# A change to a kernel

A Trainium2 kernel in Tile. Each change is traced through the code before it is run; then its result is given, and at the end why.

## The inputs

From the reference program:

~~~python
D_MODEL = 2048
BATCH = 1
SEQ = 256
DEPTH = 2
DEC_BATCH = 1
DEC_SEQ = 32
PAST_LEN = 256
CHUNK = 64
N_AB_LAYERS = (DEPTH + 1) // 2
N_ATT_LAYERS = DEPTH // 2
RMS_EPS = 1e-6
MIX_WIDTH = D_MODEL
H_RET = 4
DV_RET = MIX_WIDTH // 2 // H_RET
DK_RET = DV_RET
H_GLA = 4
DV_GLA = MIX_WIDTH // 2 // H_GLA
DK_GLA = DV_GLA // 2
GLA_GATE_RANK = 16
GLA_GATE_TAU = 16.0
ROPE_BASE = 10000.0
AB_SPLIT = (H_RET * DK_RET, H_RET * DK_RET, H_RET * DV_RET, H_RET * DV_RET,
            H_GLA * DK_GLA, H_GLA * DK_GLA, H_GLA * DV_GLA, H_GLA * DV_GLA, GLA_GATE_RANK)
AB_IN_WIDTH = 2 * H_RET * DK_RET + 2 * H_RET * DV_RET + 2 * H_GLA * DK_GLA + 2 * H_GLA * DV_GLA + GLA_GATE_RANK
H_ATT = 16
DH_ATT = MIX_WIDTH // H_ATT
LEFT_CHUNKS = 8
MAX_REL = 256
NEG_INF = -1e30
D_FF = 5632
CONV_W = 3
kernel_name = "hybrid_streaming_retention_gla_chunkattn_convffn_step"
~~~

The reference program's inputs, by name, type and shape:

~~~text
x_prompt: float32 [1, 256, 2048]
x_sample: float32 [1, 32, 2048]
state_ret: float32 [1, 1, 4, 256, 256]
state_gla: float32 [1, 1, 4, 128, 256]
cache_attn_k: float32 [1, 1, 256, 16, 128]
cache_attn_v: float32 [1, 1, 256, 16, 128]
state_ffn_conv: float32 [2, 1, 2, 5632]
norm_mix_g: float32 [2, 2048]
w_in_ab: float32 [1, 2048, 7184]
gla_gate_w2: float32 [1, 16, 512]
gla_gate_b: float32 [1, 512]
ret_norm_g: float32 [1, 256]
gla_norm_g: float32 [1, 256]
w_out_ab: float32 [1, 2048, 2048]
w_qkv_att: float32 [1, 2048, 6144]
rel_bias_att: float32 [1, 16, 513]
w_out_att: float32 [1, 2048, 2048]
norm_ffn_g: float32 [2, 2048]
w_ffn_up: float32 [2, 2048, 11264]
ffn_conv_w: float32 [2, 3, 5632]
ffn_conv_b: float32 [2, 5632]
w_ffn_down: float32 [2, 5632, 2048]
norm_final_g: float32 [2048]
~~~

## The kernel

This version passes the check below.

~~~python
import numpy as np
import concourse.bass as bass
from concourse import mybir
F32 = mybir.dt.float32
F32R = mybir.dt.float32r
U32 = mybir.dt.uint32
AF = mybir.ActivationFunctionType
ALU = mybir.AluOpType
PSUM = bass.MemoryType.PSUM
P = 128
D = 2048
KD = D // P
TP = 256
TS = 32
T = TP + TS
FF = 5632
NF = FF // P
HALF = NF // 2
EPS = 1e-6
H_RET = 4
H_GLA = 4
H_ATT = 16
RANK = 16
WCH = 8
LEVELS = (128, 64, 32, 16, 8, 4, 2)
RELW = 2 * 256 + 1 + TS
NEG = -1e30
QA, KA, VA, GA, QB, KB, VB, GB = 0, 8, 16, 24, 32, 36, 40, 48
class Trunk:
    def __init__(self, tc, a, ctx):
        self.tc, self.nc, self.a = tc, tc.nc, a
        pool = lambda name, bufs, **kw: ctx.enter_context(tc.tile_pool(name=name, bufs=bufs, **kw))
        self.cp = pool("const", 1)
        self.wp = pool("wts", 4)
        self.sp = pool("small", 2)
        self.acc_ps = pool("acc", 4, space=PSUM)
        self.mm_ps = pool("mm", 4, space=PSUM)
    def const(self, name, shape, dt=F32, src=None, eng=None):
        t = self.cp.tile(shape, dt, name=name, tag=name)
        if src is not None:
            (eng or self.nc.gpsimd).dma_start(t, src)
        return t
    def weights(self, src, n, lo=False):
        nc = self.nc
        w = self.wp.tile([P, WCH, P], F32, name="w", tag="w", bufs=4)[:, :n, :]
        h = self.wp.tile([P, WCH, P], F32R, name="wh", tag="wh", bufs=3)[:, :n, :]
        l = self.wp.tile([P, WCH, P], F32R, name="wl", tag="wl", bufs=3)[:, :n, :]
        nc.sync.dma_start(w, src)
        nc.scalar.copy(h, w)
        nc.vector.tensor_tensor(l, w, h.bitcast(F32), op=ALU.subtract)
        return h, l
    def project(self, src, xh, xl, nk, k0=0, chunks=None, part=None, ps=None):
        if ps is None:
            ps = self.acc_ps.tile([P, 512], F32, name="acc", tag="acc")[:, :T]
        chunks = chunks or range(0, nk, WCH)
        for c in chunks if part is None else chunks[part : part + 1]:
            n = min(WCH, nk - c)
            h, l = self.weights(src[:, k0 + c : k0 + c + n, :], n)
            for j in range(n):
                first, last = c == chunks[0] and j == 0, c == chunks[-1] and j == n - 1
                self.passes(ps, h[:, j, :], l[:, j, :], xh[c + j], xl[c + j], first, last)
        return ps
    def input_product(self, w):
        return self.project(w, self.xh, self.xl, KD)
    def passes(self, ps, h, l, xh, xl, first, last):
        nc = self.nc
        nc.tensor.matmul(ps, lhsT=h, rhs=xh, start=first, stop=False)
        nc.tensor.matmul(ps, lhsT=h, rhs=xl, start=False, stop=False)
        nc.tensor.matmul(ps, lhsT=l, rhs=xh, start=False, stop=last)
    def first_project(self, src, x):
        nc = self.nc
        ps = self.acc_ps.tile([P, 512], F32, name="acc", tag="acc")[:, :T]
        for c in range(0, KD, WCH):
            cuts = (0, 2, 8) if c == 0 else (8, 12, 16)
            for i, j in zip(cuts, cuts[1:]):
                nc.sync.dma_start(x[:, i:j, :], self.a["xT"][:, i:j, :])
                if j == cuts[1]:
                    h, l = self.weights(src[:, c : c + WCH, :], WCH)
            for j in range(WCH):
                k = c + j
                self.gain_in(k, 0)
                self.passes(ps, h[:, j, :], l[:, j, :], self.xh[k], self.xl[k], k == 0, k == KD - 1)
        return ps
    def first_squares(self, x):
        nc, sq = self.nc, x
        for c in range(0, KD, 4):
            nc.scalar.activation(sq[:, c : c + 4, :], x[:, c : c + 4, :], AF.Square)
            if c:
                nc.vector.tensor_tensor(sq[:, 0:4, :], sq[:, 0:4, :], sq[:, c : c + 4, :], op=ALU.add)
        nc.vector.tensor_tensor(sq[:, 0:2, :], sq[:, 0:2, :], sq[:, 2:4, :], op=ALU.add)
        nc.vector.tensor_tensor(sq[:, 0, :], sq[:, 0, :], sq[:, 1, :], op=ALU.add)
        self.ssq = sq[:, 0, :]
    def mm(self):
        return self.mm_ps.tile([P, 512], F32, name="mm", tag="mm")
    def split(self, h, l, v):
        self.nc.scalar.copy(h, v)
        self.nc.vector.tensor_tensor(l, v, h.bitcast(F32), op=ALU.subtract)
    def rsqrt(self, out, ms_ps, inv_n, p=P, n=T, tag="rs"):
        nc = self.nc
        v = self.sp.tile([p, n], F32, name="rv", tag=tag + "v", bufs=1)
        s = self.sp.tile([p, n], F32, name="rsq", tag=tag + "s", bufs=1)
        y = self.sp.tile([p, n], F32, name="ry", tag=tag + "y", bufs=1)
        nc.vector.tensor_scalar(v, ms_ps, inv_n, EPS, op0=ALU.mult, op1=ALU.add)
        nc.scalar.activation(s, v, AF.Sqrt)
        nc.vector.reciprocal(y, s)
        nc.vector.tensor_tensor(s, y, y, op=ALU.mult)
        nc.vector.scalar_tensor_tensor(s, s, -0.5, v, op0=ALU.mult, op1=ALU.mult)
        nc.vector.scalar_tensor_tensor(out, s, 1.5, y, op0=ALU.add, op1=ALU.mult)
    def norm_in(self, k, n):
        self.gain_in(k, n)
        self.square_in(k)
    def gain_in(self, k, n):
        nc = self.nc
        g = self.gains[:, n, k : k + 1]
        nc.scalar.activation(self.xh[k], self.x[k], AF.Copy, scale=g)
        nc.vector.scalar_tensor_tensor(
            self.xl[k], self.x[k], g, self.xh[k].bitcast(F32), op0=ALU.mult, op1=ALU.subtract
        )
    def square_in(self, k, apart=False):
        nc = self.nc
        if apart:
            self.sq_last = self.sp.tile([P, T], F32, name="sql", tag="sq", bufs=2)
            nc.scalar.activation(self.sq_last, self.x[k], AF.Square)
        elif k == 0:
            self.ssq = self.sp.tile([P, T], F32, name="ssq", tag="ssq", bufs=2)
            nc.scalar.activation(self.ssq, self.x[k], AF.Square)
        else:
            sq = self.sp.tile([P, T], F32, name="sq", tag="sq", bufs=2)
            nc.scalar.activation(sq, self.x[k], AF.Square)
            nc.vector.tensor_tensor(self.ssq, self.ssq, sq, op=ALU.add)
    def norm_stat(self):
        nc = self.nc
        m = T // 3
        ps = self.mm()
        parts = [self.ssq] + ([self.sq_last] if self.sq_last is not None else [])
        for t in range(3):
            for i, x in enumerate(parts):
                nc.tensor.matmul(
                    ps[:m, t : t + 1], lhsT=x[:, t * m : (t + 1) * m], rhs=self.ones[:, :1],
                    start=i == 0, stop=i == len(parts) - 1,
                )
        r = self.sp.tile([m, 3], F32, name="rn", tag="rn", bufs=1)
        self.rsqrt(r, ps[:m, :3], 1.0 / D, m, 3, "rn")
        d = self.sp.tile([m, 3, m], F32, name="rd", tag="rd", bufs=1)
        for t in range(3):
            nc.vector.tensor_scalar(d[:, t, :], self.ident[:m, :m], r[:, t : t + 1], None, op0=ALU.mult)
        ps = self.mm()[:, :T]
        for t in range(3):
            nc.tensor.matmul(
                ps[:, t * m : (t + 1) * m], lhsT=self.ones[:m, :], rhs=d[:, t, :], start=True, stop=True
            )
        nc.scalar.copy(self.R, ps)
    def run(self, ctx):
        nc, a = self.nc, self.a
        self.xh = [self.const(f"xh{k}", [P, T], F32R) for k in range(KD)]
        self.xl = [self.const(f"xl{k}", [P, T], F32R) for k in range(KD)]
        self.R = self.const("R", [P, T])
        self.ones = self.const("ones", [P, P])
        nc.vector.memset(self.ones, 1.0)
        self.gains = self.const("gains", [P, 5, KD], F32, a["gains"], nc.scalar)
        self.sq_last = None
        with self.tc.tile_pool(name="in", bufs=1) as pool:
            sums = self.start(pool)
        bp = ctx.enter_context(self.tc.tile_pool(name="b", bufs=1))
        self.bh = [bp.tile([P, T], F32R, name=f"bh{k}", tag=f"bh{k}") for k in range(KD)]
        self.bl = [bp.tile([P, T], F32R, name=f"bl{k}", tag=f"bl{k}") for k in range(KD)]
        with self.tc.tile_pool(name="ab", bufs=1) as pool:
            self.ab_mixer(pool, *sums)
        with self.tc.tile_pool(name="x", bufs=1) as xp:
            x = xp.tile([P, KD, T], F32, name="x", tag="x")
            self.x = [x[:, k, :] for k in range(KD)]
            for k in range(0, KD, 4):
                nc.sync.dma_start(x[:, k : k + 4, :], a["xT"][:, k : k + 4, :])
            self.out_proj(a["w_out_ab"], 1, (WCH, 0))
            with self.tc.tile_pool(name="f0", bufs=2) as pool:
                self.ffn(pool, 0, 2)
            with self.tc.tile_pool(name="c", bufs=2) as pool:
                self.chain(
                    [self.att_head(pool, hd) for hd in range(H_ATT)],
                    lambda: self.out_start(a["w_out_att"], (0, WCH)),
                )
            self.out_proj(a["w_out_att"], 3, (0, WCH))
            with self.tc.tile_pool(name="f1", bufs=2) as pool:
                self.ffn(pool, 1, 4)
    def chain(self, heads, tail):
        next(heads[0])
        for i, h in enumerate(heads):
            next(h)
            if i + 1 < len(heads):
                next(heads[i + 1])
            else:
                tail()
            next(h, None)
    def out_start(self, w, chunks):
        self.started = [self.project(w[m], self.bh, self.bl, KD, chunks=chunks, part=0) for m in range(2)]
    def start(self, pool):
        nc, a = self.nc, self.a
        w = a["w_in"]
        x_in = self._one(pool, "x_in", [P, KD, T])
        wlo = self._one(pool, "wlo", [P, KD, RANK], a["w_lo"])
        self.x = [x_in[:, k, :] for k in range(KD)]
        k0 = self.first_project(w[KB], x_in)
        lo_ps = self.acc_ps.tile([P, 512], F32, name="acc", tag="acc")[:, :T]
        for c in range(0, KD, WCH):
            h = self.wp.tile([P, WCH, P], F32R, name="wh", tag="wh", bufs=3)
            nc.gpsimd.memset(h.bitcast(F32)[:, :, 2 * RANK :], 0.0)
            src = wlo[:, c : c + WCH, :]
            nc.scalar.copy(h[:, :, :RANK], src)
            nc.vector.tensor_tensor(
                h[:, :, RANK : 2 * RANK], src, h[:, :, :RANK].bitcast(F32), op=ALU.subtract
            )
            for j in range(WCH):
                k = c + j
                nc.tensor.matmul(lo_ps, lhsT=h[:, j, :], rhs=self.xh[k], start=k == 0, stop=False)
                nc.tensor.matmul(lo_ps, lhsT=h[:, j, :], rhs=self.xl[k], start=False, stop=k == KD - 1)
        q0 = self.input_product(w[QB])
        self.first_squares(x_in)
        self.ident = self.const("ident", [P, P], F32, a["ident"])
        self.norm_stat()
        return k0, q0, lo_ps
    def out_proj(self, w, n, chunks):
        for m in range(KD):
            if m < len(self.started):
                ps = self.project(w[m], self.bh, self.bl, KD, chunks=chunks, part=1, ps=self.started[m])
            else:
                ps = self.project(w[m], self.bh, self.bl, KD, chunks=chunks)
            self.nc.vector.tensor_tensor(self.x[m], self.x[m], ps, op=ALU.add)
            self.norm_in(m, n)
        self.norm_stat()
    def ffn(self, pool, layer, n):
        nc, a = self.nc, self.a
        convp = self._one(pool, "convp", [P, NF, 4], a["convp"][:, layer])
        hist = self._one(pool, "hist", [P, NF, 2], a["hist"][:, layer])
        conv_out = self._one(pool, "conv_out", [P, NF, 4])
        gps = [self._one(pool, f"gp{i}", [P, T + 4]) for i in range(3)]
        for gp in gps:
            nc.gpsimd.memset(gp[:, 0:2], 0.0)
        bh = self.bh + [self._one(pool, f"bh{k}", [P, T], None, F32R) for k in range(KD, HALF)]
        bl = self.bl + [self._one(pool, f"bl{k}", [P, T], None, F32R) for k in range(KD, HALF)]
        up, down = a["w_ffn_up"][layer], a["w_ffn_down"][layer]
        last = layer == 1
        for half in range(2):
            for fl in range(HALF):
                f = half * HALF + fl
                g = self.input_product(up[f])
                u = self.input_product(up[NF + f])
                gp = gps[f % 3]
                nc.gpsimd.tensor_copy(gp[:, TP + 2 : TP + 4], hist[:, f, :])
                nc.vector.tensor_tensor(gp[:, 2 : TP + 2], g[:, :TP], self.R[:, :TP], op=ALU.mult)
                nc.vector.tensor_tensor(gp[:, TP + 4 :], g[:, TP:], self.R[:, TP:], op=ALU.mult)
                nc.gpsimd.tensor_copy(conv_out[:, f, 0:2], gp[:, TP : TP + 2])
                nc.gpsimd.tensor_copy(conv_out[:, f, 2:4], gp[:, T + 2 : T + 4])
                cw = convp[:, f, :]
                W = T + 2
                gc = pool.tile([P, W], F32, name="gc", tag="gc")
                nc.vector.tensor_scalar(gc, gp[:, 0:W], cw[:, 0:1], cw[:, 3:4], op0=ALU.mult, op1=ALU.add)
                for w in (1, 2):
                    nc.vector.scalar_tensor_tensor(
                        gc, gp[:, w : w + W], cw[:, w : w + 1], gc, op0=ALU.mult, op1=ALU.add
                    )
                s = pool.tile([P, W], F32, name="sg", tag="sg")
                nc.scalar.activation(s, gc, AF.Silu)
                v = pool.tile([P, T], F32, name="v", tag="v")
                nc.vector.tensor_tensor(v, u, self.R, op=ALU.mult)
                nc.vector.tensor_tensor(v[:, :TP], v[:, :TP], s[:, :TP], op=ALU.mult)
                nc.vector.tensor_tensor(v[:, TP:], v[:, TP:], s[:, TP + 2 :], op=ALU.mult)
                self.split(bh[fl], bl[fl], v)
            if last and half == 1:
                nc.scalar.activation(self.R[:, :1], self.R[:, :1], AF.Sqrt)
            if half == 1:
                nc.gpsimd.dma_start(a["conv_out"][:, layer], conv_out)
            for m in range(KD):
                ps = self.project(down[m], bh, bl, HALF, half * HALF)
                nc.vector.tensor_tensor(self.x[m], self.x[m], ps, op=ALU.add)
                if half == 1:
                    if last:
                        self.square_in(m, m == KD - 1)
                        if m < KD - 1:
                            nc.scalar.activation(self.x[m], self.x[m], AF.Copy, scale=self.gains[:, n, m : m + 1])
                    else:
                        self.norm_in(m, n)
        self.norm_stat()
        if last:
            y = pool.tile([P, KD, T], F32, name="y", tag="y", bufs=1)
            cuts = (0, 2, 6, 11, 16)
            for i, j in zip(cuts, cuts[1:]):
                for k in range(i, j):
                    if k == KD - 1:
                        nc.vector.scalar_tensor_tensor(
                            y[:, k, :], self.x[k], self.gains[:, n, k : k + 1], self.R, op0=ALU.mult, op1=ALU.mult
                        )
                        continue
                    eng = nc.gpsimd if k % 3 == 1 else nc.vector
                    eng.tensor_tensor(y[:, k, :], self.x[k], self.R, op=ALU.mult)
                nc.sync.dma_start(a["yT"][:, i:j, :], y[:, i:j, :])
    def gate(self, pool, w, i):
        z = pool.tile([P, T], F32, name=f"gz{i}", tag=f"gz{i}", bufs=1)
        self.nc.vector.tensor_tensor(z, self.input_product(w), self.R, op=ALU.mult)
        return z
    def head_out(self, pool, o, gates, hd, g):
        nc = self.nc
        sq = pool.tile([P, T], F32, name="hsq", tag="hsq", bufs=1)
        sq2 = pool.tile([P, T], F32, name="hsq2", tag="hsq2", bufs=1)
        nc.scalar.activation(sq, o[0], AF.Square)
        nc.scalar.activation(sq2, o[1], AF.Square)
        nc.vector.tensor_tensor(sq, sq, sq2, op=ALU.add)
        ps = self.mm()[:, :T]
        nc.tensor.matmul(ps, lhsT=self.ones, rhs=sq, start=True, stop=True)
        rstd = pool.tile([P, T], F32, name="hr", tag="hr", bufs=2)
        self.rsqrt(rstd, ps, 1.0 / 256)
        for i in range(2):
            z = gates[i]
            nc.scalar.activation(z, z, AF.Silu)
            on = pool.tile([P, T], F32, name="on", tag="on", bufs=2)
            nc.vector.scalar_tensor_tensor(on, o[i], g[:, i : i + 1], rstd, op0=ALU.mult, op1=ALU.mult)
            nc.vector.tensor_tensor(on, on, z, op=ALU.mult)
            self.split(self.bh[2 * hd + i], self.bl[2 * hd + i], on)
    def to_tokens(self, pool, feats, name, width, scale=None, bufs=1):
        nc = self.nc
        out = pool.tile([P, 3, width], F32, name=name, tag=name, bufs=bufs)
        for t in range(3):
            n = P if t < 2 else TS
            ps = self.mm()
            for i, f in enumerate(feats):
                nc.tensor.transpose(ps[:n, i * P : (i + 1) * P], f[:, t * P : t * P + n], self.ident)
            if scale is None:
                nc.scalar.copy(out[:n, t, :], ps[:n, :width])
            else:
                nc.vector.tensor_scalar(out[:n, t, :], ps[:n, :width], scale[:n, t : t + 1], None, op0=ALU.mult)
        return out
    def scaled(self, pool, ps, name, scale=None, rev=False):
        nc = self.nc
        z = pool.tile([P, T], F32, name=name, tag=name)
        if scale is None:
            nc.vector.tensor_tensor(z[:, ::-1] if rev else z, ps, self.R, op=ALU.mult)
        else:
            nc.vector.scalar_tensor_tensor(z, ps, scale, self.R, op0=ALU.mult, op1=ALU.mult)
        return z
    def ab_mixer(self, pool, k0, q0, lo_ps):
        nc, a = self.nc, self.a
        w = a["w_in"]
        one = lambda name, shape, src=None, dt=F32: self._one(pool, name, shape, src, dt)
        la = [one("lah", [P, 3, 512], None, F32R), one("lal", [P, 3, 512], None, F32R)]
        lvl = one("lvl", [P, 9, P], None, F32R)
        for i, n in ((0, 8), (8, 1)):
            f = self.wp.tile([P, WCH, P], F32, name="w", tag="w", bufs=4)[:, :n, :]
            nc.sync.dma_start(f, a["lvl"][:, i : i + n, :])
            nc.scalar.copy(lvl[:, i : i + n, :], f)
        masks = one("masks", [P, 7, 64], a["masks"], U32)
        eyem = self.ident.bitcast(U32)
        w2 = one("w2", [2 * RANK + 1, 512], a["w2"])
        lo = one("lo", [2 * RANK + 1, T])
        nc.vector.memset(lo, 1.0)
        nc.vector.tensor_tensor(lo[: 2 * RANK], lo_ps[: 2 * RANK], self.R[: 2 * RANK], op=ALU.mult)
        hg = one("hg", [P, 2, 2], a["hg"])
        def gates():
            e = pool.tile([P, 9, T], F32, name="E", tag="E").rearrange("p l t -> p (l t)")
            z = []
            for t in range(3):
                n = P if t < 2 else TS
                z.append((self.mm()[:n], e[:n, t * 512 : (t + 1) * 512], n))
                ps, x, _ = z[t]
                nc.tensor.matmul(ps, lhsT=lo[:, t * P : t * P + n], rhs=w2, start=True, stop=True)
                nc.scalar.activation(x, ps, AF.Abs)
            for _, x, _ in z:
                nc.scalar.activation(x, x, AF.Exp, scale=-1.0)
            for _, x, _ in z:
                nc.scalar.activation(x, x, AF.Ln, bias=1.0)
            for t, (ps, x, n) in enumerate(z):
                nc.vector.scalar_tensor_tensor(x, ps, 0.0, x, op0=ALU.min, op1=ALU.subtract)
                self.split(la[0][:n, t, :], la[1][:n, t, :], x)
        late = {}
        def ret(hd):
            if hd == 0:
                late["cos"], late["sin"] = one("cosR", [P, T], a["cos"]), one("sinR", [P, T], a["sin"])
                for t in late.values():
                    nc.vector.tensor_tensor(t, t, self.R, op=ALU.mult)
                late["kdec"] = one("kdec", [P, H_RET, 3], a["kdec"])
                late["qdec"] = one("qdec", [P, H_RET, TS], a["qdec"])
            yield from self.ret_head(pool, hd, w, late["cos"], late["sin"], late["kdec"], late["qdec"], hg)
        heads = [
            self.gla_head(pool, hd, w, la, lvl, masks, eyem, hg, (k0, q0, gates) if hd == 0 else None)
            for hd in range(H_GLA)
        ] + [ret(hd) for hd in range(H_RET)]
        self.chain(heads, lambda: self.out_start(a["w_out_ab"], (WCH, 0)))
    def _one(self, pool, name, shape, src=None, dt=F32):
        t = pool.tile(shape, dt, name=name, tag=name, bufs=1)
        if src is not None:
            self.nc.gpsimd.dma_start(t, src)
        return t
    def gla_head(self, pool, hd, w, la, lvl, masks, eyem, hg, first):
        nc, a = self.nc, self.a
        k = first[0] if first else self.input_product(w[KB + hd])
        k = self.scaled(pool, k, "k0")
        q = first[1] if first else self.input_product(w[QB + hd])
        q = self.scaled(pool, q, "q0", P**-0.5)
        yield
        v = [self.scaled(pool, self.input_product(w[VB + 2 * hd]), "v0")]
        if first:
            first[2]()
        v.append(self.scaled(pool, self.input_product(w[VB + 2 * hd + 1]), "v1"))
        z = [self.gate(pool, w[GB + 2 * hd], 0)] if first else []
        vt = self.to_tokens(pool, v, "vt", 256, bufs=2)
        st = pool.tile([P, 256], F32, name="st", tag="st")
        nc.gpsimd.dma_start(st, a["state_gla"][hd])
        E = pool.tile([P, 9, T], F32, name="E", tag="E", bufs=1)
        d = slice(hd * P, (hd + 1) * P)
        def decay(ps, t, n, m):
            for i in range(2):
                nc.tensor.matmul(ps, lhsT=la[i][:n, t, d], rhs=m, start=i == 0, stop=i == 1)
        for t in range(2):
            c = slice(t * P, (t + 1) * P)
            ps = self.mm()
            decay(ps, t, P, lvl[:, 0:4, :])
            nc.scalar.activation(E[:, 0:4, c], ps.rearrange("p (l t) -> p l t", l=4), AF.Exp)
            ps = self.mm()
            if t == 0:
                decay(ps[:, :384], t, P, lvl[:, 4:7, :])
                decay(ps[:, 384:], t, P, lvl[:, 8, :])
            else:
                decay(ps, t, P, lvl[:, 4:8, :])
            nc.scalar.activation(E[:, 4:8, c], ps.rearrange("p (l t) -> p l t", l=4), AF.Exp)
        ps = self.mm()
        decay(ps[:, :P], 1, P, lvl[:, 8, :])
        decay(ps[:, P : P + 7 * TS], 2, TS, lvl[:TS, 2:9, :TS])
        nc.scalar.activation(E[:, 8, P:TP], ps[:, :P], AF.Exp)
        nc.scalar.activation(
            E[:, 2:9, TP:], ps[:, P : P + 7 * TS].rearrange("p (l t) -> p l t", l=7), AF.Exp
        )
        z.append(self.gate(pool, w[GB + 2 * hd + len(z)], len(z)))
        pT = [pool.tile([P, T - t * P], F32, name=f"pT{t}", tag=f"pT{t}") for t in range(2)]
        pS = pool.tile([TS, TS], F32, name="pS", tag="pS")
        nc.gpsimd.memset(pT[0][:, :P], 0.0)
        nc.gpsimd.memset(pT[1][:, :P], 0.0)
        nc.gpsimd.memset(pS, 0.0)
        sc = [self.mm(), self.mm(), self.mm()]
        halves = lambda x, l: x.rearrange("p (b two h) -> p b two h", two=2, h=l // 2)
        for i, l in enumerate(LEVELS):
            n = T if l <= TS else TP
            qk = pool.tile([P, T], F32, name="qk", tag="qk", bufs=3)
            for s, src in ((0, k), (1, q)):
                nc.vector.tensor_tensor(
                    halves(qk[:, :n], l)[:, :, s, :],
                    halves(src[:, :n], l)[:, :, s, :],
                    halves(E[:, i, :n], l)[:, :, s, :],
                    op=ALU.mult,
                )
            for t in range(2 if l > TS else 3):
                m = P if t < 2 else TS
                x = qk[:, t * P : t * P + m]
                rhs = halves(x, l)[:, :, 1, :]
                o = sc[t][:m, i * 64 : i * 64 + m // 2]
                nc.tensor.matmul(o, lhsT=x, rhs=rhs, start=True, stop=True)
        for t in range(3):
            m = P if t < 2 else TS
            dst = pT[t][:, :P] if t < 2 else pS
            for i, l in enumerate(LEVELS):
                if l > m:
                    continue
                hv = halves(dst, l)[:, :, 1, :]
                shape = dict(h=l // 2)
                nc.vector.copy_predicated(
                    hv,
                    masks[:m, i, : m // 2].rearrange("p (b h) -> p b h", **shape),
                    sc[t][:m, i * 64 : i * 64 + m // 2].rearrange("p (b h) -> p b h", **shape),
                )
        qk = pool.tile([P, T], F32, name="qk", tag="qk", bufs=3)
        nc.vector.tensor_tensor(qk[:, :P], k[:, :P], E[:, 7, :P], op=ALU.mult)
        nc.vector.tensor_tensor(qk[:, P:], q[:, P:], E[:, 7, P:], op=ALU.mult)
        ps = self.mm()
        nc.tensor.matmul(ps[:, :P], lhsT=qk[:, :P], rhs=qk[:, P:TP], start=True, stop=True)
        for t in range(3):
            m = P if t < 2 else TS
            c = slice(t * P, t * P + m)
            dst = pT[t][:, :P] if t < 2 else pS
            nc.tensor.matmul(ps[:m, P + t * P : P + t * P + m], lhsT=k[:, c], rhs=q[:, c], start=True, stop=True)
        nc.scalar.copy(pT[0][:, P:TP], ps[:, :P])
        for t in range(3):
            m = P if t < 2 else TS
            dst = pT[t][:, :P] if t < 2 else pS
            nc.vector.copy_predicated(dst, eyem[:m, :m], ps[:m, P + t * P : P + t * P + m])
        if not first:
            z.append(self.gate(pool, w[GB + 2 * hd + 1], 1))
        o = []
        for i in range(2):
            c = slice(i * P, (i + 1) * P)
            po = self.mm()[:, :T]
            nc.tensor.matmul(po[:, :TP], lhsT=vt[:, 0, c], rhs=pT[0][:, :TP], start=True, stop=False)
            nc.tensor.matmul(po[:, P:TP], lhsT=vt[:, 1, c], rhs=pT[1][:, :P], start=False, stop=True)
            nc.tensor.matmul(po[:, TP:], lhsT=vt[:TS, 2, c], rhs=pS, start=True, stop=False)
            nc.tensor.matmul(po[:, TP:], lhsT=st[:, c], rhs=qk[:, TP:], start=False, stop=True)
            ob = pool.tile([P, T], F32, name=f"o{i}", tag=f"o{i}", bufs=2)
            nc.scalar.copy(ob, po)
            o.append(ob)
        kf = pool.tile([P, T], F32, name="kf", tag="kf", bufs=1)
        nc.vector.tensor_scalar(kf[:, :P], qk[:, :P], E[:, 7, TP - 1 : TP], None, op0=ALU.mult)
        nc.vector.tensor_tensor(kf[:, P:], k[:, P:], E[:, 8, P:], op=ALU.mult)
        kft = self.to_tokens(pool, [kf], "kt", P)
        ps = self.mm()
        for t in range(2):
            nc.tensor.matmul(ps[:, :256], lhsT=kft[:, t, :], rhs=vt[:, t, :], start=t == 0, stop=t == 1)
        nc.tensor.matmul(ps[:, 256:], lhsT=kft[:TS, 2, :], rhs=vt[:TS, 2, :], start=True, stop=True)
        so = pool.tile([P, 2, 256], F32, name="so", tag="so", bufs=1)
        nc.scalar.copy(so[:, 0, :], ps[:, :256])
        nc.vector.scalar_tensor_tensor(
            so[:, 1, :], st, E[:, 7, T - 1 : T], ps[:, 256:], op0=ALU.mult, op1=ALU.add
        )
        nc.gpsimd.dma_start(a["gla_out"][hd], so)
        yield
        self.head_out(pool, o, z, 4 + hd, hg[:, 1, :])
    def ret_head(self, pool, hd, w, cosR, sinR, kdec, qdec, hg):
        nc, a = self.nc, self.a
        dec = pool.tile([P, 416], F32, name="dec", tag="dec")
        nc.gpsimd.dma_start(dec, a["dec"][hd])
        st = pool.tile([P, 2, 256], F32, name="st", tag="st")
        nc.gpsimd.dma_start(st, a["state_ret"][hd])
        def rope(base, name):
            z = [self.input_product(w[base + 2 * hd + i]) for i in range(2)]
            out = [pool.tile([P, T], F32, name=f"{name}{i}", tag=f"{name}{i}") for i in range(2)]
            for i, op in ((0, ALU.subtract), (1, ALU.add)):
                tmp = pool.tile([P, T], F32, name="rt", tag="rt", bufs=2)
                nc.vector.tensor_tensor(out[i], z[i], cosR, op=ALU.mult)
                nc.vector.tensor_tensor(tmp, z[1 - i], sinR, op=ALU.mult)
                nc.vector.tensor_tensor(out[i], out[i], tmp, op=op)
            return out
        k = rope(KA, "k")
        q = rope(QA, "q")
        yield
        v = [
            self.scaled(pool, self.input_product(w[VA + 2 * hd + i]), f"v{i}")
            for i in range(2)
        ]
        kt = self.to_tokens(pool, k, "kt", 256, kdec[:, hd, :])
        ps = self.mm()
        for i in range(2):
            nc.tensor.matmul(ps[:, :TP], lhsT=k[i][:, :P], rhs=q[i][:, :TP], start=i == 0, stop=i == 1)
        for i in range(2):
            nc.tensor.matmul(ps[:, TP : TP + P], lhsT=k[i][:, P:TP], rhs=q[i][:, P:TP], start=i == 0, stop=i == 1)
        for i in range(2):
            nc.tensor.matmul(ps[:TS, 384:416], lhsT=k[i][:, TP:], rhs=q[i][:, TP:], start=i == 0, stop=i == 1)
        pT = pool.tile([P, 416], F32, name="pT0", tag="pT0")
        nc.vector.tensor_tensor(pT[:, :384], ps[:, :384], dec[:, :384], op=ALU.mult)
        nc.vector.tensor_tensor(pT[:TS, 384:], ps[:TS, 384:416], dec[:TS, 384:], op=ALU.mult)
        qs = pool.tile([P, 2, TS], F32, name="qs", tag="qs")
        for i in range(2):
            nc.vector.tensor_tensor(qs[:, i, :], q[i][:, TP:], qdec[:, hd, :], op=ALU.mult)
        z = [self.gate(pool, w[GA + 2 * hd], 0)]
        vt = self.to_tokens(pool, v, "vt", 256, bufs=2)
        z.append(self.gate(pool, w[GA + 2 * hd + 1], 1))
        o = []
        for i in range(2):
            c = slice(i * P, (i + 1) * P)
            po = self.mm()[:, :T]
            nc.tensor.matmul(po[:, :TP], lhsT=vt[:, 0, c], rhs=pT[:, :TP], start=True, stop=False)
            nc.tensor.matmul(po[:, P:TP], lhsT=vt[:, 1, c], rhs=pT[:, TP : TP + P], start=False, stop=True)
            nc.tensor.matmul(po[:, TP:], lhsT=vt[:TS, 2, c], rhs=pT[:TS, 384:], start=True, stop=False)
            for j in range(2):
                nc.tensor.matmul(po[:, TP:], lhsT=st[:, j, c], rhs=qs[:, j, :], start=False, stop=j == 1)
            ob = pool.tile([P, T], F32, name=f"o{i}", tag=f"o{i}", bufs=2)
            nc.scalar.copy(ob, po)
            o.append(ob)
        so = pool.tile([P, 2, 2, 256], F32, name="so", tag="so", bufs=1)
        g32 = float(np.float32(np.exp(TS * np.log1p(-(2.0 ** (-5.0 - hd))))))
        for i in range(2):
            c = slice(i * P, (i + 1) * P)
            ps = self.mm()
            for t in range(2):
                nc.tensor.matmul(ps[:, :256], lhsT=kt[:, t, c], rhs=vt[:, t, :], start=t == 0, stop=t == 1)
            nc.tensor.matmul(ps[:, 256:], lhsT=kt[:TS, 2, c], rhs=vt[:TS, 2, :], start=True, stop=True)
            nc.scalar.copy(so[:, 0, i, :], ps[:, :256])
            nc.vector.scalar_tensor_tensor(
                so[:, 1, i, :], st[:, i, :], g32, ps[:, 256:], op0=ALU.mult, op1=ALU.add
            )
        nc.gpsimd.dma_start(a["ret_out"][hd], so)
        yield
        self.head_out(pool, o, z, hd, hg[:, 0, :])
    def att_head(self, pool, hd):
        nc, a = self.nc, self.a
        w = a["w_qkv"]
        scale = P**-0.5
        X = mybir.AxisListType.X
        kc = pool.tile([P, TP], F32, name="kc", tag="kc")
        vc = pool.tile([P, 2, P], F32, name="vc", tag="vc")
        nc.gpsimd.dma_start(kc, a["cache_k"][hd])
        nc.gpsimd.dma_start(vc, a["cache_v"][hd])
        bias = pool.tile([P, TP], F32, name="bias", tag="bias")
        bias_s = pool.tile([TS, T], F32, name="bias_s", tag="bias_s")
        rel = a["rel"]
        toep = lambda n, m, c: bass.AP(rel.tensor, rel.offset + hd * RELW + c, [[1, n], [1, m]])
        nc.gpsimd.dma_start(bias, toep(P, TP, 256 - 127))
        nc.gpsimd.dma_start(bias_s, toep(TS, T, 256 - 31))
        nc.gpsimd.memset(bias[:64, :64], NEG)
        q = self.scaled(pool, self.input_product(w[hd]), "aq", scale)
        k = self.scaled(pool, self.input_product(w[16 + hd]), "ak", rev=True)
        nc.gpsimd.dma_start(a["k_out"][hd], k)
        yield
        v = self.scaled(pool, self.input_product(w[32 + hd]), "av", rev=True)
        nc.gpsimd.dma_start(a["v_out"][hd], v)
        vt = pool.tile([P, 3, P], F32, name="avt", tag="avt")
        ps = self.mm()
        nc.tensor.transpose(ps[:, :P], v[:, TS : TS + P], self.ident)
        nc.tensor.transpose(ps[:, P:TP], v[:, TS + P :], self.ident)
        nc.tensor.transpose(ps[:TS, TP : TP + P], v[:, :TS], self.ident)
        nc.scalar.copy(vt[:, 0:2, :], ps[:, :TP].rearrange("p (t d) -> p t d", t=2))
        nc.scalar.copy(vt[:TS, 2, :], ps[:TS, TP : TP + P])
        ps = self.mm()
        nc.tensor.matmul(ps[:, :P], lhsT=q[:, :P], rhs=k[:, TS + P :], start=True, stop=True)
        nc.tensor.matmul(ps[:, P:384], lhsT=q[:, P:TP], rhs=k[:, TS:], start=True, stop=True)
        pss = self.mm()[:TS]
        nc.tensor.matmul(pss[:, :TS], lhsT=q[:, TP:], rhs=k[:, :TS], start=True, stop=True)
        nc.tensor.matmul(pss[:, TS:T], lhsT=q[:, TP:], rhs=kc, start=True, stop=True)
        s = pool.tile([P, 384], F32, name="as", tag="as")
        ss = pool.tile([TS, T], F32, name="ass", tag="ass")
        mx = pool.tile([P, 3], F32, name="mx", tag="mx")
        sm = pool.tile([P, 3], F32, name="sm", tag="sm")
        nc.vector.memset(mx, 0.0)
        nc.vector.memset(sm, 1.0)
        nc.vector.tensor_tensor(s[:, :P], ps[:, :P], bias[:, :P], op=ALU.add)
        nc.vector.tensor_tensor(s[:, P:], ps[:, P:384], bias, op=ALU.add)
        nc.vector.tensor_tensor(ss, pss[:, :T], bias_s, op=ALU.add)
        parts = ((s[:, :P], P, 0), (s[:, P:], P, 1), (ss, TS, 2))
        for x, n, i in parts:
            nc.vector.tensor_reduce(mx[:n, i : i + 1], x, axis=X, op=ALU.max, negate=True)
        for x, n, i in parts:
            nc.scalar.activation(x, x, AF.Exp, bias=mx[:n, i : i + 1], accum_out=sm[:n, i : i + 1])
        nc.vector.reciprocal(sm, sm)
        for x, n, i in parts:
            nc.vector.tensor_scalar(x, x, sm[:n, i : i + 1], None, op0=ALU.mult)
        yield
        p0 = pool.tile([P, T], F32, name="ap0", tag="ap0")
        p1 = pool.tile([P, P + TS], F32, name="ap1", tag="ap1")
        p2 = pool.tile([TS, TS], F32, name="ap2", tag="ap2")
        ps = self.mm()
        small = self.ident[:TS, :TS]
        nc.tensor.transpose(ps[:, :P], s[:, :P], self.ident)
        nc.tensor.transpose(ps[:, P:TP], s[:, TP:384], self.ident)
        nc.tensor.transpose(ps[:, TP:T], ss[:, TS + P :], small)
        nc.scalar.copy(p0, ps[:, :T])
        ps = self.mm()
        nc.tensor.transpose(ps[:, :P], s[:, P:TP], self.ident)
        nc.tensor.transpose(ps[:, P : P + TS], ss[:, TS : TS + P], small)
        nc.tensor.transpose(ps[:TS, P + TS : P + 2 * TS], ss[:, :TS], small)
        nc.scalar.copy(p1, ps[:, : P + TS])
        nc.scalar.copy(p2, ps[:TS, P + TS : P + 2 * TS])
        po = self.mm()[:, :T]
        nc.tensor.matmul(po[:, :TP], lhsT=vt[:, 1, :], rhs=p0[:, :TP], start=True, stop=False)
        nc.tensor.matmul(po[:, P:TP], lhsT=vt[:, 0, :], rhs=p1[:, :P], start=False, stop=True)
        nc.tensor.matmul(po[:, TP:], lhsT=vc[:, 1, :], rhs=p0[:, TP:], start=True, stop=False)
        nc.tensor.matmul(po[:, TP:], lhsT=vc[:, 0, :], rhs=p1[:, P:], start=False, stop=False)
        nc.tensor.matmul(po[:, TP:], lhsT=vt[:TS, 2, :], rhs=p2, start=False, stop=True)
        self.split(self.bh[hd], self.bl[hd], po)
def _tiles(w):
    k, m = w.shape
    return np.ascontiguousarray(w.reshape(k // P, P, m // P, P).transpose(2, 1, 0, 3))
def _cols(v):
    v = v.reshape(*v.shape[:-1], v.shape[-1] // P, P)
    return np.moveaxis(v, -1, 0)
def _constants():
    f32 = np.float32
    half = 128
    inv = (10000.0 ** (-(np.arange(half, dtype=f32) / f32(half)).astype(np.float64))).astype(f32)
    pos = np.arange(T, dtype=f32)
    ang = (inv[:, None] * pos[None, :]).astype(f32).astype(np.float64)
    c = {"cos": np.cos(ang).astype(f32), "sin": np.sin(ang).astype(f32)}
    c["ident"] = np.eye(P, dtype=f32)
    s, t = np.arange(P)[:, None], np.arange(P)[None, :]
    lvl = np.zeros((P, 9, P), f32)
    masks = np.zeros((P, 7, 64), np.uint32)
    for i, l in enumerate(LEVELS):
        mid = t // l * l + l // 2
        behind = t >= mid
        lvl[:, i] = np.where(behind, (s >= mid) & (s <= t), (s > t) & (s < mid))
        m = (s // l == t // l) & (s < mid) & behind
        masks[:, i] = m[:, behind[0]]
    lvl[:, 7] = s <= t
    lvl[:, 8] = s > t
    c["lvl"], c["masks"] = lvl / f32(16.0), masks
    lg = np.log1p(-(2.0 ** (-5.0 - np.arange(H_RET))))
    dec = np.zeros((H_RET, P, 416))
    kdec = np.zeros((P, H_RET, 3))
    qdec = np.zeros((P, H_RET, TS))
    j = np.arange(P)[:, None]
    for h in range(H_RET):
        for lo, i, j0 in ((0, np.arange(TP), 0), (TP, np.arange(P, TP), P), (384, np.arange(TS), 0)):
            diff = i[None, :] - (j0 + j)
            dec[h, :, lo : lo + len(i)] = np.where(diff >= 0, np.exp(np.maximum(diff, 0) * lg[h]), 0.0) / 16
        kdec[:, h, 0] = np.exp((TP - 1 - np.arange(P)) * lg[h]) / 16
        kdec[:, h, 1] = np.exp((P - 1 - np.arange(P)) * lg[h]) / 16
        kdec[:, h, 2] = np.exp(np.maximum(TS - 1 - np.arange(P), 0) * lg[h]) / 16
        qdec[:, h, :] = np.exp((np.arange(TS) + 1.0) * lg[h])
    c["dec"], c["kdec"], c["qdec"] = dec.astype(f32), kdec.astype(f32), qdec.astype(f32)
    return c
_OUTS = {
    "yT": (P, KD, T),
    "ret_out": (H_RET, P, 2, 2, 256),
    "gla_out": (H_GLA, P, 2, 256),
    "k_out": (H_ATT, P, T),
    "v_out": (H_ATT, P, T),
    "conv_out": (P, 2, NF, 4),
}
def kernel(**inputs):
    from contextlib import ExitStack
    import concourse.bacc as bacc
    import concourse.tile as tile
    from concourse.bass_utils import run_bass_kernel_spmd
    x = {k: np.asarray(v) for k, v in inputs.items()}
    arr = dict(_constants())
    xt = np.concatenate([x["x_prompt"][0], x["x_sample"][0]], axis=0)
    arr["xT"] = xt.T.reshape(KD, P, T).transpose(1, 0, 2)
    g = np.stack(
        [x["norm_mix_g"][0], x["norm_ffn_g"][0], x["norm_mix_g"][1], x["norm_ffn_g"][1], x["norm_final_g"]]
    )
    arr["gains"] = _cols(g)
    arr["w_in"] = _tiles(x["w_in_ab"][0][:, : 56 * P])
    arr["w_lo"] = x["w_in_ab"][0][:, 56 * P :].reshape(KD, P, RANK).transpose(1, 0, 2)
    arr["w_out_ab"] = _tiles(x["w_out_ab"][0])
    arr["w_qkv"] = _tiles(x["w_qkv_att"][0])
    arr["w_out_att"] = _tiles(x["w_out_att"][0])
    arr["w_ffn_up"] = np.stack([_tiles(w) for w in x["w_ffn_up"]])
    arr["w_ffn_down"] = np.stack([_tiles(w) for w in x["w_ffn_down"]])
    arr["w2"] = np.concatenate([x["gla_gate_w2"][0], x["gla_gate_w2"][0], x["gla_gate_b"]], axis=0)
    arr["hg"] = _cols(np.concatenate([x["ret_norm_g"], x["gla_norm_g"]], axis=0))
    cp = np.concatenate([x["ffn_conv_w"], x["ffn_conv_b"][:, None]], axis=1)
    arr["convp"] = _cols(cp).transpose(0, 1, 3, 2)
    arr["hist"] = _cols(x["state_ffn_conv"][:, 0]).transpose(0, 1, 3, 2)
    arr["state_ret"] = x["state_ret"][0, 0].reshape(H_RET, 2, P, 256).transpose(0, 2, 1, 3)
    arr["state_gla"] = x["state_gla"][0, 0]
    arr["cache_k"] = x["cache_attn_k"][0, 0, ::-1].transpose(1, 2, 0)
    arr["cache_v"] = x["cache_attn_v"][0, 0, ::-1].reshape(2, P, H_ATT, P).transpose(2, 1, 0, 3)
    rel = x["rel_bias_att"][0]
    arr["rel"] = np.concatenate([rel, np.repeat(rel[:, -1:], TS, axis=1)], axis=1)
    arr = {k: np.ascontiguousarray(v) for k, v in arr.items()}
    nc = bacc.Bacc("TRN2", target_bir_lowering=False, num_devices=1)
    aps = {
        k: nc.dram_tensor(f"in_{k}", v.shape, mybir.dt.from_np(v.dtype), kind="ExternalInput").ap()
        for k, v in arr.items()
    }
    for k, s in _OUTS.items():
        aps[k] = nc.dram_tensor(f"out_{k}", s, F32, kind="ExternalOutput").ap()
    with tile.TileContext(nc) as tc, ExitStack() as ctx:
        Trunk(tc, aps, ctx).run(ctx)
    r = run_bass_kernel_spmd(nc, [{f"in_{k}": v for k, v in arr.items()}], core_ids=[0])
    o = {k: np.asarray(r.results[0][f"out_{k}"]) for k in _OUTS}
    y = o["yT"].transpose(2, 1, 0).reshape(T, D)
    ret = o["ret_out"].transpose(2, 0, 3, 1, 4).reshape(2, 1, 1, H_RET, 256, 256)
    gla = o["gla_out"].transpose(2, 0, 1, 3).reshape(2, 1, 1, H_GLA, P, 256)
    kk = o["k_out"][:, :, ::-1].transpose(2, 0, 1)[None, None]
    vv = o["v_out"][:, :, ::-1].transpose(2, 0, 1)[None, None]
    cv = o["conv_out"].reshape(P, 2, NF, 2, 2).transpose(3, 1, 4, 2, 0).reshape(2, 2, 1, 2, FF)
    out = (
        y[None, :TP], y[None, TP:], ret[0], gla[0], kk[:, :, :TP], vv[:, :, :TP], cv[0],
        ret[1], gla[1], kk[:, :, TP:], vv[:, :, TP:], cv[1],
    )
    return tuple(np.ascontiguousarray(z) for z in out)
~~~

## The check

Each version is built for the chip and then run in the instruction-level simulator with its race detector on. The run must end, and the outputs must be finite and agree with the reference within bounds. A version can fail by a data race, a semaphore race, a deadlock, NaN or inf, wrong values, a read of memory that it has not written, or a refusal by the build. The simulator fills memory that was never written with NaN and refuses most reads of bytes that still belong to an earlier tile. Tile gives a tile its slot at its first write; tiles of one tag take their slots in the order in which the code first writes them, while other ready work may be reordered; a deadlock over slots is found when the kernel is built. The race detector takes semaphore waits and drains, with what follows from them, as order. Queue order serves between TensorE's matmuls and transposes, except in the row-tile case below; on another engine it does not order a compute instruction's write after an earlier compute instruction's read, whatever the distance. It also counts as data races, when nothing orders them, two engines on one PSUM bank and 32-partition quadrant, reads included; two matmuls from different row tiles of one tiling mode into one bank and quadrant; and two Pool instructions in which different Q7 cores both read or both write the same 16 partitions, the cores being counted from each operand's start partition. A wait on an engine's compute instruction covers its earlier compute instructions. Most reads of SBUF or PSUM bytes last written under another tensor's name are refused, padding included.

## Change 1, to the kernel above

~~~diff
--- before.py
+++ after.py
@@ -176,21 +176,22 @@
                 self.ffn(pool, 0, 2)
             with self.tc.tile_pool(name="c", bufs=2) as pool:
                 self.chain(
-                    [self.att_head(pool, hd) for hd in range(H_ATT)],
+                    [self.att_head(pool, hd) for hd in range(H_ATT)], 3,
                     lambda: self.out_start(a["w_out_att"], (0, WCH)),
                 )
             self.out_proj(a["w_out_att"], 3, (0, WCH))
             with self.tc.tile_pool(name="f1", bufs=2) as pool:
                 self.ffn(pool, 1, 4)
-    def chain(self, heads, tail):
-        next(heads[0])
-        for i, h in enumerate(heads):
-            next(h)
-            if i + 1 < len(heads):
-                next(heads[i + 1])
-            else:
-                tail()
-            next(h, None)
+    def chain(self, heads, front, tail):
+        for _ in range(front):
+            next(heads[0])
+        for h, n in zip(heads, heads[1:] + [None]):
+            for i in range(front):
+                if n is not None:
+                    next(n)
+                elif i == 0:
+                    tail()
+                next(h, None)
     def out_start(self, w, chunks):
         self.started = [self.project(w[m], self.bh, self.bl, KD, chunks=chunks, part=0) for m in range(2)]
     def start(self, pool):
@@ -382,7 +383,7 @@
             self.gla_head(pool, hd, w, la, lvl, masks, eyem, hg, (k0, q0, gates) if hd == 0 else None)
             for hd in range(H_GLA)
         ] + [ret(hd) for hd in range(H_RET)]
-        self.chain(heads, lambda: self.out_start(a["w_out_ab"], (WCH, 0)))
+        self.chain(heads, 2, lambda: self.out_start(a["w_out_ab"], (WCH, 0)))
     def _one(self, pool, name, shape, src=None, dt=F32):
         t = pool.tile(shape, dt, name=name, tag=name, bufs=1)
         if src is not None:
@@ -400,7 +401,6 @@
             first[2]()
         v.append(self.scaled(pool, self.input_product(w[VB + 2 * hd + 1]), "v1"))
         z = [self.gate(pool, w[GB + 2 * hd], 0)] if first else []
-        vt = self.to_tokens(pool, v, "vt", 256, bufs=2)
         st = pool.tile([P, 256], F32, name="st", tag="st")
         nc.gpsimd.dma_start(st, a["state_gla"][hd])
         E = pool.tile([P, 9, T], F32, name="E", tag="E", bufs=1)
@@ -428,6 +428,7 @@
             E[:, 2:9, TP:], ps[:, P : P + 7 * TS].rearrange("p (l t) -> p l t", l=7), AF.Exp
         )
         z.append(self.gate(pool, w[GB + 2 * hd + len(z)], len(z)))
+        vt = self.to_tokens(pool, v, "vt", 256, bufs=2)
         pT = [pool.tile([P, T - t * P], F32, name=f"pT{t}", tag=f"pT{t}") for t in range(2)]
         pS = pool.tile([TS, TS], F32, name="pS", tag="pS")
         nc.gpsimd.memset(pT[0][:, :P], 0.0)
@@ -596,6 +597,13 @@
         yield
         v = self.scaled(pool, self.input_product(w[32 + hd]), "av", rev=True)
         nc.gpsimd.dma_start(a["v_out"][hd], v)
+        yield
+        ps = self.mm()
+        nc.tensor.matmul(ps[:, :P], lhsT=q[:, :P], rhs=k[:, TS + P :], start=True, stop=True)
+        nc.tensor.matmul(ps[:, P:384], lhsT=q[:, P:TP], rhs=k[:, TS:], start=True, stop=True)
+        pss = self.mm()[:TS]
+        nc.tensor.matmul(pss[:, :TS], lhsT=q[:, TP:], rhs=k[:, :TS], start=True, stop=True)
+        nc.tensor.matmul(pss[:, TS:T], lhsT=q[:, TP:], rhs=kc, start=True, stop=True)
         vt = pool.tile([P, 3, P], F32, name="avt", tag="avt")
         ps = self.mm()
         nc.tensor.transpose(ps[:, :P], v[:, TS : TS + P], self.ident)
@@ -603,12 +611,6 @@
         nc.tensor.transpose(ps[:TS, TP : TP + P], v[:, :TS], self.ident)
         nc.scalar.copy(vt[:, 0:2, :], ps[:, :TP].rearrange("p (t d) -> p t d", t=2))
         nc.scalar.copy(vt[:TS, 2, :], ps[:TS, TP : TP + P])
-        ps = self.mm()
-        nc.tensor.matmul(ps[:, :P], lhsT=q[:, :P], rhs=k[:, TS + P :], start=True, stop=True)
-        nc.tensor.matmul(ps[:, P:384], lhsT=q[:, P:TP], rhs=k[:, TS:], start=True, stop=True)
-        pss = self.mm()[:TS]
-        nc.tensor.matmul(pss[:, :TS], lhsT=q[:, TP:], rhs=k[:, :TS], start=True, stop=True)
-        nc.tensor.matmul(pss[:, TS:T], lhsT=q[:, TP:], rhs=kc, start=True, stop=True)
         s = pool.tile([P, 384], F32, name="as", tag="as")
         ss = pool.tile([TS, T], F32, name="ass", tag="ass")
         mx = pool.tile([P, 3], F32, name="mx", tag="mx")
@@ -642,6 +644,7 @@
         nc.tensor.transpose(ps[:TS, P + TS : P + 2 * TS], ss[:, :TS], small)
         nc.scalar.copy(p1, ps[:, : P + TS])
         nc.scalar.copy(p2, ps[:TS, P + TS : P + 2 * TS])
+        yield
         po = self.mm()[:, :T]
         nc.tensor.matmul(po[:, :TP], lhsT=vt[:, 1, :], rhs=p0[:, :TP], start=True, stop=False)
         nc.tensor.matmul(po[:, P:TP], lhsT=vt[:, 0, :], rhs=p1[:, :P], start=False, stop=True)
~~~

### Trace

1. Hunks in order.
 - `run`: `chain` gets the argument 3 for attention.
 - `chain`: new body with `front`; it changes generator order only.
 - `ab_mixer`: passes 2.
 - `gla_head`, two hunks: `vt = self.to_tokens(...)` moves below the decay matmuls and the second `gate`; it touches tags `vt`, `v0`, `v1`, `mm`.
 - `att_head`, first hunk: a `yield` after `v_out`, and the score matmuls (`ps`, `pss`, two `mm` tiles) now stand before the `avt` block.
 - `att_head`, second hunk: the old score block is removed below `avt`.
 - `att_head`, third hunk: a `yield` before `po`.

2. `chain` with front 2. The `gla_head` and `ret_head` generators have two yields, so three parts each.
 - First: `next(heads[0])` twice gives h0.1, h0.2.
 - First pair: i=0 runs h1.1 then h0.3; i=1 runs h1.2 then `next(h, None)` on an exhausted h0, which returns None.
 - Middle pair h3, h4: h4.1, h3.3, h4.2.
 - Last, n None: `tail()`, h7.3, then a harmless None.
 The old order was h0.1, h0.2, h1.1, h0.3, h1.2, h2.1 and so on, which is identical. The tail takes `chunks=(WCH, 0)`, part 0, so `bh[8..15]`; these are written by the GLA heads as `4 + hd`, all finished by then.

3. `chain` with front 3. `att_head` now has four yields, hence five parts: A (q, k), B (v), C (scores, `avt`, softmax), D (p transposes), E (`po`, `split`).
 - Start: h0 A, B, C.
 - First pair: h1A, h0D, h1B, h0E, h1C, None on h0.
 - Middle pair h7, h8: h8A, h7D, h8B, h7E, h8C.
 - Last: tail, h15D, h15E, None.
 Every head reaches E. The tail's part 0 is chunk 0, `bh[0..7]`, written in the E parts of heads 0 to 7, well before.

4. Could two buffers per tag in pool "c" be too few? At h2A the new `kc`, `vc`, `bias`, `aq`, `ak` need the slots of h0. h0E, the last reader of `vc`, `avt`, `ap0`, is written before h1C and hence before h2A. At most two heads are live, against `bufs=2`. No slot cycle arises here.

5. GLA move. Does `v` survive until the new place of `vt`? Tags `v0` and `v1` have one buffer each in pool "ab" and are next written in the following head's part 2, after this head's part 2 has ended. Between old and new place stand `decay` tiles of `mm`, each drained by an Exp, and one `gate`, which uses `acc`. `to_tokens` takes three `mm` tiles, each copied out, before `sc = [self.mm(), self.mm(), self.mm()]` holds three of four. The first reader of `vt` is the `po` matmul, further down. Rows 32 to 127 of `vt[:, 2]` are never read, since `vt[:TS, 2, c]` limits it. This place is sound.

6. Part C of `att_head`, by Python name binding. In the new order:
 - `ps = self.mm()`: call this tile S1. The matmuls write S1[:, :128] and S1[:, 128:384].
 - `pss = self.mm()[:TS]`: tile S2, columns 0 to 287 written.
 - `vt = pool.tile(...)`, then an unchanged line, `ps = self.mm()`: tile S3. The name `ps` now means S3.
 - Transposes write S3[:, 0:128], S3[:, 128:256] and S3[:32, 256:384], the last from `ps[:TS, TP : TP + P]`.
 - Two scalar copies read exactly those regions into `vt`.
 Then comes the unchanged softmax: `nc.vector.tensor_tensor(s[:, :P], ps[:, :P], bias[:, :P], op=ALU.add)`. Which tile is `ps` here? The deleted hunk held the `ps = self.mm()` that used to stand between the `avt` block and this line, and nothing replaces it. So `ps` is S3, the transposed values, not the scores.

7. Extents of the reads. The first add reads S3[:, 0:128], written on all 128 partitions: finite, but it is v instead of q·k. The second add is `nc.vector.tensor_tensor(s[:, P:], ps[:, P:384], bias, op=ALU.add)`, reading 256 columns on 128 partitions. Columns 128 to 255 are written. Columns 256 to 383 are written on partitions 0 to 31 only, by the transpose of `v[:, :TS]`, whose output has 32 rows. Partitions 32 to 127 of columns 256 to 383 have no write under S3 before this read.

8. Might something have filled those bytes legitimately? S3 is a slot of the `mm` tag, with four banks reused since the start. Earlier tiles, such as `norm_stat`'s `[:, :T]` output or the GLA score and state tiles, wrote parts of the bank under other tiles. Those bytes therefore either belong to an earlier tile or were never written. The Trainium skill's PSUM page says a matmul touches only the data it names: on inactive partitions of a written quadrant the data stays. Here quadrants 1 to 3 are not written at all by the 32-row output. The read hits 96 partitions by 128 columns of foreign bytes in every head, h0 first.

9. Does another fault come sooner? S1 has no reader after its matmuls, so its slot can be released when they finish; S1, S2, S3 make three of four, with no deadlock. S2 is still read by `ss` through `pss`, correctly. VectorE reads one PSUM operand and one SBUF operand, which is legal. The orphaned S1 raises no ordering problem: later reuse of its bank is by the same tag's tracking. The build sees a legal access pattern inside a [128, 512] tile.

10. Remaining hunk: the `yield` before `po`. Between D and E of one head stands the next head's B. `p0`, `p1`, `p2` are SBUF tiles with two buffers, and no PSUM tile is held across the yield. The `po` reads `vt[:TS, 2, :]`, which is written. Nothing further.

11. Weighing. The reordering in `chain` and the GLA move hold up. The certain fault is the rebinding of `ps`: the second score add in h0 part C reads S3 beyond what the transposes wrote, on every schedule. Wrong attention values would follow as well, but the read of another tile's or unwritten PSUM is met first, in the same head's softmax. The forecast is a refusal of that read.

Verdict before the run: it reads memory that it has not written, or goes out of bounds (chance of passing: 2 in 100).

### Result

The version read memory that it had not written, or went out of bounds.

~~~text
RuntimeError: Attempt to read data for psum tensor mm_15351 (id: 332) accessed memory that's potentially conflicting with
  - mm_5004 (line 94, 
~~~

## Trying a fix

Steps 6 and 7 found it: `mm_15351` is likely S3 and `mm_5004` an earlier tile; line 94 is likely the `mm` allocation, and the message is cut there. The adds need S1 back, so S3 takes its own name, keeping the new order.

~~~diff
--- before.py
+++ after.py
@@ -606,10 +606,10 @@
         nc.tensor.matmul(pss[:, TS:T], lhsT=q[:, TP:], rhs=kc, start=True, stop=True)
         vt = pool.tile([P, 3, P], F32, name="avt", tag="avt")
-        ps = self.mm()
-        nc.tensor.transpose(ps[:, :P], v[:, TS : TS + P], self.ident)
-        nc.tensor.transpose(ps[:, P:TP], v[:, TS + P :], self.ident)
-        nc.tensor.transpose(ps[:TS, TP : TP + P], v[:, :TS], self.ident)
-        nc.scalar.copy(vt[:, 0:2, :], ps[:, :TP].rearrange("p (t d) -> p t d", t=2))
-        nc.scalar.copy(vt[:TS, 2, :], ps[:TS, TP : TP + P])
+        pv = self.mm()
+        nc.tensor.transpose(pv[:, :P], v[:, TS : TS + P], self.ident)
+        nc.tensor.transpose(pv[:, P:TP], v[:, TS + P :], self.ident)
+        nc.tensor.transpose(pv[:TS, TP : TP + P], v[:, :TS], self.ident)
+        nc.scalar.copy(vt[:, 0:2, :], pv[:, :TP].rearrange("p (t d) -> p t d", t=2))
+        nc.scalar.copy(vt[:TS, 2, :], pv[:TS, TP : TP + P])
         s = pool.tile([P, 384], F32, name="as", tag="as")
         ss = pool.tile([TS, T], F32, name="ass", tag="ass")
~~~

With `pv` for the transposes, both adds through `ps` read S1, whose columns 0 to 383 the score matmuls write on all 128 partitions. With S1 and S2 now live across the `avt` block, three of the four `mm` slots are held; the copies out of `pv` wait on its transposes and, from head 2 on, for an `avt` slot that an earlier head's `po` matmuls free, and those are written earlier, so no slot cycle arises. SBUF totals stay the same. A second fault hidden behind this one in the later attention heads is the small remaining risk. Chance of passing: 95 in 100.

The patched version passed the check.

The run confirms that no refusal is left and that the outputs agree with the reference; the patched version was not run on a chip. The patch cures the fault: both score adds read the tile of the score matmuls again. It adds no order and gives up nothing of the change. Naming the score tile apart in its allocation, two matmuls and two adds would serve as well. The moved `vt` and the added yields were not tested alone.

## Why change 1 failed

The rule is the check's: most reads of bytes that still belong to an earlier tile are refused, and the read by the second score add on VectorE is one of them. Before the change, the second `ps = self.mm()` below the `avt` block protected the adds, since it bound `ps` to the score tile after the copies into `vt`.

On a chip the softmax would be taken over transposed `v` and stale PSUM, so k-dependent prompt scores are lost: wrong values, by the code (not run).

The trace in hindsight. Steps 6 and 7 decided it and hold. Step 8 left open whether the bytes were never written or an earlier tile's; the message speaks for an earlier tile's, at least for part of them. The patched version keeps the reordered `chain`, the moved `vt` in `gla_head` and the added yields, so what steps 2 to 5 and 10 closed holds in that run of the check. The cause needed no left-out line; only which read the message means is likely rather than printed.

To carry over. When a block that assigns a reused name such as `ps` is moved above another block that assigns it too, check which tile each unchanged later read now names, and compare the read's partitions and columns with what was written to that tile.
